# A change to a kernel

A Trainium2 kernel in Tile for eight cores. Each change is traced through the code before it is run; then its result is given, and at the end why.

## The inputs

From the reference program:

~~~python
D_MODEL = 1024
BATCH = 1
SEQ = 512
DEPTH = 1
HEAD_DIM = 64
Q_BLOCK = 128
NORM_EPS = 1e-6
REL_BUCKETS = 32
REL_MAX_DIST = 2048
A_HEADS = 8
A_IDX_HEADS = 4
A_IDX_DIM = 64
A_TOPK_MAX = 256
B_HEADS = 8
B_KV_HEADS = 2
B_GROUP = B_HEADS // B_KV_HEADS
B_CMP_LEN = 32
B_CMP_STRIDE = 16
B_SEL_LEN = 64
B_SEL_TOPK_MAX = 16
B_WINDOW = 512
B_Q_BLOCK = 64
C_GROUPS = ((128, 1), (512, 4), (2048, 16))
C_HEADS_PER_GROUP = 4
C_HEADS = C_HEADS_PER_GROUP * len(C_GROUPS)
C_PAD = 2048
REL_HEADS = A_HEADS + B_HEADS + C_HEADS
D_FF = ((8 * D_MODEL + 3 * 256 - 1) // (3 * 256)) * 256
IN_SIZES = (
    A_HEADS * HEAD_DIM,
    HEAD_DIM,
    HEAD_DIM,
    A_IDX_HEADS * A_IDX_DIM,
    A_IDX_DIM,
    A_IDX_HEADS,
    B_HEADS * HEAD_DIM,
    6 * B_KV_HEADS * HEAD_DIM,
    3 * B_HEADS,
    3 * C_HEADS * HEAD_DIM,
    3 * D_MODEL,
)
IN_TOTAL = sum(IN_SIZES)
kernel_name = "hybrid_dsa_nsa_dilated_gated_block"
_gather_rows = jax.vmap(lambda a, i: a[i])
def setup_float32(seed: int = 0) -> dict:
    key = jax.random.key(0)
    ks = jax.random.split(key, 14)
    def nrm(k, shape, scale):
        return jax.random.normal(k, shape, jnp.float32) * scale
    return {
        "x": nrm(ks[0], (BATCH, SEQ, D_MODEL), 1.0),
        "norm1_g": 1.0 + nrm(ks[1], (DEPTH, D_MODEL), 0.1),
        "norm2_g": 1.0 + nrm(ks[2], (DEPTH, D_MODEL), 0.1),
        "w_in": nrm(ks[3], (DEPTH, D_MODEL, IN_TOTAL), D_MODEL ** -0.5),
        "qk_norm_g": 1.0 + nrm(ks[4], (DEPTH, 6, HEAD_DIM), 0.1),
        "nsa_cmp_pos": nrm(ks[5], (DEPTH, 2, B_CMP_LEN, HEAD_DIM), 0.5),
        "nsa_cmp_w": nrm(ks[6], (DEPTH, 2, B_CMP_LEN, HEAD_DIM, HEAD_DIM), (B_CMP_LEN * HEAD_DIM) ** -0.5),
        "w_branch_a": nrm(ks[7], (DEPTH, A_HEADS * HEAD_DIM, D_MODEL), (A_HEADS * HEAD_DIM) ** -0.5),
        "w_branch_b": nrm(ks[8], (DEPTH, B_HEADS * HEAD_DIM, D_MODEL), (B_HEADS * HEAD_DIM) ** -0.5),
        "w_branch_c": nrm(ks[9], (DEPTH, C_HEADS_PER_GROUP * HEAD_DIM, D_MODEL), (C_HEADS_PER_GROUP * HEAD_DIM) ** -0.5),
        "w_out": nrm(ks[10], (DEPTH, D_MODEL, D_MODEL), D_MODEL ** -0.5),
        "w_ffn_in": nrm(ks[11], (DEPTH, D_MODEL, 2 * D_FF), D_MODEL ** -0.5),
        "w_ffn_out": nrm(ks[12], (DEPTH, D_FF, D_MODEL), D_FF ** -0.5),
        "rel_bias": nrm(ks[13], (REL_BUCKETS, REL_HEADS), 0.5),
    }
def setup_float32(seed=0):
    import zlib
    import numpy as np
    out = dict(_drawn_inputs(seed))
    spreads = {}
    factors = {}
    for name, (base, spread) in spreads.items():
        noise = np.random.default_rng([zlib.crc32(name.encode()), seed]).standard_normal(out[name].shape)
        drawn = base * np.exp(spread * noise) if base else spread * noise
        out[name] = jnp.asarray(drawn.astype(out[name].dtype))
    for name, factor in factors.items():
        out[name] = (out[name] * factor).astype(out[name].dtype)
    return out
def setup_inputs():
    return {k: jnp.asarray(v).astype(jnp.bfloat16) for k, v in setup_float32(0).items()}
~~~

## The kernel

This version passes the check below. Parts that the changes do not touch are left out, as marked.

~~~python
import math
import ml_dtypes
import numpy as np
import concourse.bass as bass
from concourse import mybir
A = mybir.AluOpType
F = mybir.ActivationFunctionType
AX = mybir.AxisListType
BF = mybir.dt.bfloat16
FP = mybir.dt.float32
NEG = -1e30
C8 = ("core_a", "core_b", "hbm")
# ... lines 13 to 36 left out
def _consts():
    bf = ml_dtypes.bfloat16
    p = np.arange(128)
    ident = np.eye(128)
    flip = ident[:, ::-1]
# ... lines 42 to 60 left out
    ct = np.zeros((128, 8, 8), np.float32)
# ... lines 62 to 73 left out
def kernel(tc, ins, outs):
# ... lines 75 to 84 left out
    scr = nc.dram_tensor("bias_scr", (5, 2176), BF)
    pid = nc.partition_id()
    groups = [list(range(8))]
    from contextlib import ExitStack
    es = ExitStack()
    with es:
        pool = es.enter_context(tc.sbuf_pool(name="sb", bufs=1))
        rot = es.enter_context(tc.sbuf_pool(name="rot", bufs=2))
        ps = es.enter_context(tc.psum_pool(name="ps", bufs=1))
        BUFS = {"S": 3, "mm": 2, "PT": 2, "O": 1}
        def pst(tag, shape=(128, 512), dt=FP):
            return ps.tile(list(shape), dt, tag=tag, bufs=BUFS[tag], name=tag)
        kvall = pool.tile([128, 8, 512], BF, name="kvall")
        cmpall = pool.tile([128, 8, 32], BF, name="cmpall")
# ... lines 99 to 107 left out
        every = [kvall, cmpall] + oAB + zall + x2all + ssall + pall + fall
        cc = es.enter_context(tc.collective(
            replica_groups=groups, shared_outs=[e[:] for e in every] + [mskall, oC], sems=16))
        sems = list(cc.sems)
        nsem = [0]
        def exch(dst, src, **kw):
            k = nsem[0]
            nsem[0] += 1
# ... lines 116 to 127 stand in the diff
        xt = pool.tile([128, 4, 1024], BF, name="xt", tag="big0")
# ... lines 129 to 140 stand in the diff
        nc.gpsimd.dma_start(out=ohc0[:], in_=ohc0_d[:, bass.ds(1 - par, 1024)])
        ct = pool.tile([128, 8], FP, name="ct")
        nc.gpsimd.dma_start(out=ct[:], in_=ct_d[:, bass.ds(pid * 8, 8)])
        posn = pool.tile([32, 128], BF, name="posn")
        kvsel = (pid > 1) * 1
# ... lines 146 to 153 stand in the diff
        flight = []
        def ld(dst, src, after=None):
            i = nc.sync.dma_start(out=dst, in_=src)
            if after is not None:
                tc.add_manual_dep(i.ins, after.ins.name, SYNC, reason="later load")
            if len(flight) >= 3:
                tc.add_manual_dep(i.ins, flight[-3].ins.name, SYNC, reason="loads in flight")
            flight.append(i)
            return i
        def wload(dst, off, n, after=None):
            ld(dst, w_in[0, :, bass.ds(off, n)].rearrange("(k p) c -> p k c", p=128), after)
# ... lines 165 to 171 left out
        kvoff = nc.s_assert_within(kvoff, 512, 2116, skip_runtime_bounds_check_because="the core index is 0 to 7")
        wload(w_t0[:], kvoff, 128)
        w_ak = wtile(128, "w_ak")
        wload(w_ak[:, :, 0:64], pid * 64, 64)
        wload(w_ak[:, :, 64:128], jj * 64 + C_K, 64)
# ... lines 177 to 185 left out
        w_bq = wtile(128, "w_bq")
        wload(w_bq[:, :, 0:64], pid * 64 + 964, 64)
        wcm = pool.tile([128, 32, 64], BF, name="wcm", tag="b2")
        for hh in range(2):
            ld(wcm[64 * hh:64 * hh + 64], ins["nsa_cmp_w"][0, bass.ds(kvsel, 1)].rearrange("k l d e -> d (k l) e"))
# ... lines 191 to 196 left out
        epst = pool.tile([128, 1], FP, name="epst")
        nc.vector.memset(epst[:], EPS)
        def fill(n, tag="O"):
            if n:
                t = pst(tag)
                for _ in range(n):
                    nc.tensor.matmul(t[:], ident, cA[:, 0:512], start=True, stop=True)
# ... lines 204 to 221 stand in the diff
            nc.scalar.activation(ss[:, i, 2:3], ss[:, i, 0:1], F.Ln, scale=1.0 / 1024, bias=ss[:, i, 1:2])
            nc.scalar.activation(ss[:, i, 2:3], ss[:, i, 2:3], F.Exp, scale=-0.5)
        def hnorm(i):
            nc.vector.tensor_scalar(hn[:, i, :], xt[:, i, :], ss[:, i, 2:3], None, A.mult)
            for k in range(8):
                nc.tensor.transpose(tps[k // 2][:, k % 2, 128 * i:128 * i + 128], hn[:, i, 128 * k:128 * k + 128], ident)
        def hevac(k, c):
            d, t = hT[:, k, c], tps[k // 2][:, k % 2, c]
            if k % 2:
                nc.vector.tensor_scalar(d, t, g1f[:, k:k + 1], None, A.mult)
            else:
                nc.scalar.activation(d, t, F.Copy, scale=g1f[:, k:k + 1])
        vrow = pool.tile([5, 2176], BF, name="vrow", tag="b3")
        def vmm(src, n, tag):
            bp = pst(tag)
            nc.tensor.matmul(bp[0:5, 0:n], relc[:], src, start=True, stop=True)
            return bp
        stats(0)
        stats(1)
        hnorm(0)
# ... lines 242 to 247 stand in the diff
        hnorm(2)
        lo, hi = slice(0, 256), slice(256, 512)
        for k in range(4):
            hevac(k, lo)
        fill(2)
        hnorm(3)
        for k in range(4, 8):
            hevac(k, lo)
# ... lines 256 to 264 stand in the diff
        def full(k):
            return hT[:, k, :]
        def mine(k):
            return hT[:, k, bass.ds(pid * 64, 64)]
        def parity(k):
            return hT[:, k, bass.ds(par, 256, step=2)]
        class Norm:
            def __init__(self, src, dst, gain, n, p0=0, p1=128, expscale=-0.5, perm=False):
                self.__dict__.update(locals())
            def sq_(self):
                p0, p1, n = self.p0, self.p1, self.n
                self.sq = rot.tile([128, 512], BF, name="sq")
                nc.scalar.activation(self.sq[p0:p1, 0:n], self.src, F.Square)
            def ms_(self):
# ... lines 279 to 285 stand in the diff
                p0, p1, n = self.p0, self.p1, self.n
                def view(a):
                    return a.rearrange("p (v b) -> p b v", b=2) if self.perm else a
                if isinstance(self.dst, tuple):
                    for hh, d in enumerate(self.dst):
                        sl = slice(64 * hh, 64 * hh + 64)
# ... lines 292 to 297 stand in the diff
        nc.gpsimd.dma_start(out=stc[:], in_=st_d[:, :])
        selg = pool.tile([128, 64], BF, name="selg")
        nc.gpsimd.dma_start(out=selg[:], in_=cA_d[:, bass.ds(gg * 64, 64)])
# ... lines 301 to 306 stand in the diff
            (nc.vector.tensor_copy if n_ % 2 else nc.scalar.copy)(vrow[:, o:o + n], bp[0:5, 0:n])
        ikT = pool.tile([128, 512], BF, name="ikT")
        nc.scalar.copy(ikT[:], t1[:])
        iqp = pst("O")
        for p_ in range(2):
            proj(iqp[:, 64 * p_:64 * p_ + 64], lambda k, p_=p_: w_idx[:, k, 128 * p_:128 * p_ + 128], mine)
        iqT = pool.tile([128, 128], BF, name="iqT")
        nc.vector.tensor_copy(iqT[:], iqp[:, 0:128])
        iwp = pst("PT")
        for k in range(8):
            nc.tensor.matmul(iwp[0:64, 0:4], mine(k), w_idx[:, k, 320:324], start=(k == 0), stop=(k == 7))
        vlast = vmm(ohs[:, 1024:1152], 128, "PT")
        iw = pool.tile([64, 4], FP, name="iw")
        nc.vector.tensor_copy(iw[:], iwp[0:64, 0:4])
        nc.vector.tensor_copy(vrow[:, 1024:1152], vlast[0:5, 0:128])
        nc.gpsimd.dma_start(out=scr[:, :], in_=vrow[:])
# ... lines 323 to 328 stand in the diff
        sps = [pst("S"), pst("S"), pst("S"), pst("O")]
        for p_ in range(2):
            for e in range(2):
                r_ = slice(64 * e, 64 * e + 64)
                nc.tensor.matmul(sps[2 * p_ + e][0:64, :], iqT[r_, 64 * p_:64 * p_ + 64], ikT[r_, :], start=True, stop=True)
        N0.sq_()
        rls = [rot.tile([64, 512], BF, name="rl", bufs=4) for _ in range(4)]
        for p_ in range(2):
# ... lines 337 to 345 stand in the diff
        proj(ak[:], lambda k: w_ak[:, k, :], full, range(6, 8))
        kv_done = N0.out_()
# ... lines 348 to 366 stand in the diff
        st = pool.tile([64, 16], FP, name="st")
        cand = bs[:, 3:4]
        def bis0():
            nc.vector.tensor_reduce(bs[:, 0:1], sraw[:], AX.X, A.max)
            nc.vector.tensor_reduce(bs[:, 1:2], sraw[:], AX.X, A.min)
            nc.vector.tensor_tensor(sc[:], sraw[:], imask[:], A.add)
            nc.vector.tensor_tensor(bs[:, 2:3], bs[:, 0:1], bs[:, 1:2], A.subtract)
            nc.vector.tensor_scalar(bs[:, 2:3], bs[:, 2:3], 1.02, 1e-30, A.mult, A.add)
            nc.vector.tensor_scalar(st[:], stc[0:64, :], bs[:, 2:3], None, A.mult)
            nc.vector.tensor_tensor(cand, bs[:, 1:2], st[:, 0:1], A.add)
        nbis = [0]
        def bis(n):
            for _ in range(n):
                it = nbis[0]
                if it == NBIS:
                    return
                nbis[0] += 1
                nc.vector.tensor_scalar(jk[:], sc[:], cand, 0.0, A.is_ge, A.add, accum_out=bs[:, 4:5])
                nc.vector.tensor_scalar(bs[:, 5:6], bs[:, 4:5], 128.0, 0.5, A.is_ge, A.subtract)
                nc.vector.scalar_tensor_tensor(cand, bs[:, 5:6], st[:, it:it + 1], cand, A.mult, A.add)
        def bisend():
            bis(NBIS)
            nc.vector.tensor_tensor(bs[:, 6:7], cand, st[:, NBIS:NBIS + 1], A.add)
            nc.vector.tensor_tensor(bs[:, 7:8], cand, st[:, NBIS:NBIS + 1], A.subtract)
            gehi = pool.tile([64, 512], BF, name="gehi")
            tie = pool.tile([64, 512], BF, name="tie")
            cum = pool.tile([64, 512], FP, name="cum", tag="b4")
            nc.vector.tensor_scalar(gehi[:], sc[:], bs[:, 6:7], 0.0, A.is_ge, A.add, accum_out=bs[:, 4:5])
            nc.vector.tensor_scalar(tie[:], sc[:], bs[:, 7:8], None, A.is_ge)
            nc.vector.tensor_tensor(tie[:], tie[:], gehi[:], A.subtract)
            nc.vector.tensor_tensor_scan(cum[:], tie[:], tie[:], bs[:, 4:5], A.add, A.max)
            nc.vector.scalar_tensor_tensor(tie[:], cum[:], 128.5, tie[:], A.is_le, A.mult)
            nc.vector.tensor_tensor(gehi[:], gehi[:], tie[:], A.add)
            msk = pool.tile([64, 512], BF, name="msk")
# ... lines 401 to 414 stand in the diff
        w_ab = pool.tile([128, 8, 128], BF, name="w_ab")
        ld(w_ab[0:64], ins["w_branch_a"][0].rearrange("(r p) c -> p r c", p=64))
        ld(w_ab[64:128], ins["w_branch_b"][0].rearrange("(r p) c -> p r c", p=64))
        w_c = pool.tile([128, 4, 128], BF, name="w_c")
        ld(w_c[64:128], ins["w_branch_c"][0].rearrange("(r p) c -> p r c", p=64))
        w_o = pool.tile([128, 8, 128], BF, name="w_o")
        ld(w_o[:], ins["w_out"][0].rearrange("(r p) c -> p r c", p=128))
        xs = pool.tile([128, 4, 128], BF, name="xs")
        ld(xs[:], x[0, :, bass.ds(pid * 128, 128)].rearrange("(i p) c -> p i c", p=128))
        w_fi = pool.tile([128, 8, 704], BF, name="w_fi", tag="big0")
        for u in range(2):
            ld(w_fi[:, :, 352 * u:352 * u + 352],
               ins["w_ffn_in"][0, :, bass.ds(pid * 352 + 2816 * u, 352)].rearrange("(k p) c -> p k c", p=128))
        w_fo = pool.tile([128, 3, 1024], BF, name="w_fo", tag="b2")
        ld(w_fo[:, 0:2], ins["w_ffn_out"][0, 0:256].rearrange("(k p) c -> p k c", p=128))
        ld(w_fo[0:96, 2], ins["w_ffn_out"][0, 256:352])
# ... lines 431 to 442 stand in the diff
        p1 = pst("S")
        proj(p1[:, 0:256], lambda k: w_p1[:, k, :], parity)
        N1 = Norm(p1[:, 0:256], q10T[:], gn[:, 2:3], 256, perm=True)
        N1.sq_()
        NA.ms_()
        p2 = pst("S")
        proj(p2[:, 0:256], lambda k: w_p2[:, k, :], parity)
# ... lines 450 to 463 stand in the diff
        NB = Norm(bq[:], bqT[:], gn[:, 1:2], 512)
        NB.sq_()
        N3.ms_()
        bis(2)
        N2.out_()
        cps = [pst("mm"), pst("O")]
        for l in range(32):
            for g in range(2):
                r_ = slice(64 * g, 64 * g + 64)
# ... lines 473 to 482 stand in the diff
        vp = pst("S")
        for i in range(4):
            for k in range(8):
                nc.tensor.matmul(vp[:, 128 * i:128 * i + 67], hT[:, k, 128 * i:128 * i + 128], w_v0[:, k, 0:67], start=(k == 0), stop=(k == 7))
        for g in range(2):
            r_ = slice(64 * g, 64 * g + 64)
            nc.vector.tensor_copy(cmc[r_], cps[g][r_, 32:33])
            nc.vector.tensor_scalar(cmf[r_, 0:31], cps[g][r_, 0:31], cmc[r_], None, A.add)
        NC = Norm(cmf[:, 0:31], cmt[:, 0:31], gn[:, 5:6], 31, expscale=ct[:, 6:7])
# ... lines 492 to 494 left out
        nc.vector.tensor_copy(v0[:], vpv[:, :, 0:64])
        nc.scalar.activation(bg[:], vpv[:, :, 64:67], F.Exp, scale=-1.0)
        NC.ms_()
        v12 = pool.tile([128, 2, 128], BF, name="v12")
        vq = pst("S")
        for b in range(2):
            for k in range(8):
                nc.tensor.matmul(vq[:, 128 * b:128 * b + 128], hT[:, k, bass.ds(par + 2 * b, 128, step=4)], w_v12[:, k, :], start=(k == 0), stop=(k == 7))
        bis(1)
        NC.out_()
        exch(cmpall[:], cmt[:], repeat="R p f -> S p R f")
        nc.scalar.preload_act_table_set("exp_and_others")
        nc.vector.tensor_scalar(bg[:], bg[:], 1.0, None, A.add)
        nc.vector.reciprocal(bg[:], bg[:])
        nc.vector.tensor_copy(v12[:].rearrange("p b c -> p (b c)"), vq[:, 0:256])
        vab = pool.tile([128, 4, 3, 64], BF, name="vab")
        vc = pool.tile([32, 64], BF, name="vc")
        gates = pool.tile([128, 3, 512], BF, name="gates")
# ... lines 513 to 566 stand in the diff
        def oslot(rows, fresh):
            def get():
                if fresh:
                    otile[0] = pst("O")
                return otile[0][rows, 0:128]
            return get
        L, H = slice(0, 64), slice(64, 128)
        def qkC(b):
            def f():
                s0 = pst("S")
                nc.tensor.matmul(s0[:], flip, tbC0[:, b, :], start=True, stop=False)
                nc.tensor.matmul(s0[:], q10T[64:128, b, :], k0T[64:128, :], start=False, stop=True)
                s1 = pst("S")
# ... lines 580 to 600 stand in the diff
                sp = pst("S")
                nc.tensor.matmul(sp[:, 0:W], flip, tbA[:, 512 - W:512], start=True, stop=False)
                if i:
# ... lines 604 to 610 stand in the diff
                nc.vector.tensor_copy(ocT[:, b, :], o)
                if b == 1:
                    exch(oC, ocT[:].rearrange("p b v -> p (b v)"), repeat="R p f -> S p R f")
            return f
        def postAB(i, rows, send):
            def f(o):
                nc.vector.tensor_copy(oab[i // 2][rows, 128 * (i % 2):128 * (i % 2) + 128], o)
                if send:
# ... lines 619 to 626 stand in the diff
            def f():
                mp = pst("mm")
                proj(mp[:], lambda k: w_mix[:, k, m, :], full)
                nc.scalar.activation(gates[:, m, :], mp[:], F.Tanh, scale=0.5)
                nc.vector.tensor_scalar(gates[:, m, :], gates[:, m, :], 0.5, 0.5, A.mult, A.add)
            return f
        def values():
            vt = pst("mm")
            nc.tensor.matmul(vt[0:31, 0:64], cmpall[:, 2, 0:31], selg[:], start=True, stop=True)
            nc.vector.tensor_copy(vc[0:31, :], vt[0:31, 0:64])
            for half in range(2):
                vt = pst("mm")
                for ii in range(2):
                    i = 2 * half + ii
                    for n_, (slot, sel) in enumerate(((0, ident[:, 64:128]), (4, selg[:]), (6, selg[:]))):
                        o_ = (ii * 3 + n_) * 64
                        nc.tensor.matmul(vt[:, o_:o_ + 64], kvall[:, slot, 128 * i:128 * i + 128], sel, start=True, stop=True)
                nc.vector.tensor_copy(vab[:, 2 * half:2 * half + 2].rearrange("p i n c -> p (i n c)"), vt[:, 0:384])
        x2b = pool.tile([128, 512], BF, name="x2b")
        x2g = pool.tile([128, 512], BF, name="x2g")
        def branch(h):
            def f():
                yc = pst("mm")
                for pi in range(2):
                    dst = yc[:, 256:512].rearrange("p (v b q) -> p q b v", b=2, q=2)[:, pi]
                    for j in range(4):
                        nc.tensor.matmul(dst, w_c[64:128, j, :],
                                         oC[:, 2 * j + pi, :].rearrange("p (b v) -> p b v", b=2)[:, :, 64 * h:64 * h + 64],
                                         start=(j == 0), stop=(j == 3))
                ya = pst("mm")
                for r in range(8):
                    nc.tensor.matmul(yc[:, 0:256], w_ab[64:128, r, :], oAB[h][64:128, r, :], start=(r == 0), stop=(r == 7))
                    nc.tensor.matmul(ya[:, 0:256], w_ab[0:64, r, :], oAB[h][0:64, r, :], start=(r == 0), stop=(r == 7))
                zt = rot.tile([128, 3, 256], BF, name="zt")
                c = slice(256 * h, 256 * h + 256)
                nc.vector.tensor_tensor(zt[:, 1:3, :], yc[:].rearrange("p (m t) -> p m t", m=2), gates[:, 1:3, c], A.mult)
                nc.vector.tensor_tensor(zt[:, 0, :], ya[:, 0:256], gates[:, 0, c], A.mult)
                nc.vector.tensor_tensor(zt[:, 1, :], zt[:, 1, :], zt[:, 2, :], A.add)
                nc.vector.tensor_tensor(zt[:, 0, :], zt[:, 0, :], zt[:, 1, :], A.add)
                exch(zall[h][:], zt[:, 0, :], repeat="R p f -> S p R f")
            return f
        def wout(h):
            def f():
                c = slice(256 * h, 256 * h + 256)
                x2p = pst("mm")
                for r in range(8):
                    nc.tensor.matmul(x2p[:, 0:256], w_o[:, r, :], zall[h][:, r, :], start=(r == 0), stop=False)
                for i in range(2):
                    nc.tensor.matmul(x2p[:, 128 * i:128 * i + 128], xs[:, 2 * h + i, :], ident, start=False, stop=(i == 1))
                nc.vector.tensor_scalar(x2g[:, c], x2p[:, 0:256], g2f, None, A.mult)
                exch(x2all[h][:], x2g[:, c], repeat="R p f -> S p R f")
                sq2 = rot.tile([128, 256], BF, name="sq2")
                nc.scalar.activation(sq2[:], x2p[:, 0:256], F.Square)
                nc.scalar.copy(x2b[:, c], x2p[:, 0:256])
                ssp = pst("mm")
                nc.tensor.matmul(ssp[0:1, 0:256], ones[:, 0:1], sq2[:], start=True, stop=True)
                ssr = rot.tile([1, 512], BF, name="ssr")
                nc.vector.tensor_copy(ssr[:, 0:256], ssp[0:1, 0:256])
                nc.vector.tensor_tensor(ssr[:, 256:512], ssp[0:1, 0:256], ssr[:, 0:256], A.subtract)
                exch(ssall[h][:], ssr[:], repeat="R p f -> S (R p) f")
            return f
# ... lines 688 to 711 left out
        def ffn_out(h):
            part = pool.tile([128, 8, 256], BF, name=f"part{h}", tag=f"part{h}")
            for s2_ in range(4):
                fp = pst("mm" if s2_ % 2 else "PT")
                for q_ in range(2):
                    s_ = 2 * s2_ + q_
                    for m in range(3):
                        mw = 128 if m < 2 else 96
                        nc.tensor.matmul(fp[:, 256 * q_:256 * q_ + 256], w_fo[0:mw, m, 128 * s_:128 * s_ + 128], act[h][0:mw, m, :],
# ... lines 721 to 724 left out
                else:
                    nc.scalar.copy(d, fp[:])
            exch(pall[h][:], part[:], rearrange="R p S f -> S p R f")
        def final(h):
            fin = rot.tile([128, 2, 128], BF, name="fin")
            fps = pst("mm")
            for a in range(2):
                dst = fps[:, 128 * a:128 * a + 128]
                nc.tensor.matmul(dst, x2b[:, 256 * h + 128 * a:256 * h + 128 * a + 128], ident, start=True, stop=False)
                for r in range(8):
                    nc.tensor.matmul(dst, pall[h][:, r, 128 * a:128 * a + 128], ident, start=False, stop=(r == 7))
            nc.vector.tensor_copy(fin[:].rearrange("p a d -> p (a d)"), fps[:, 0:256])
            exch(fall[h][:], fin[:], repeat="R p a d -> S p a R d")
        def store(h):
            for a in range(2):
                (nc.sync if a == 0 else nc.scalar).dma_start(
                    out=out[0, 256 * h + 128 * a:256 * h + 128 * a + 128, :], in_=fall[h][:, a].rearrange("p r d -> p (r d)"))
        mskbox = []
# ... lines 743 to 771 stand in the diff
        g_ = [ffn_in(0, 0), ffn_in(0, 1)]
        ffn_act(0, 0, g_[0])
        branch(1)()
        g_.append(ffn_in(0, 2))
        ffn_act(0, 1, g_[1])
        ffn_act(0, 2, g_[2])
        wout(1)()
        ffn_out(0)
        nc.scalar.preload_act_table_set("natural_log_exp_and_others")
        scale2(1)
        nc.scalar.preload_act_table(F.Silu)
        g_ = [ffn_in(1, 0), ffn_in(1, 1)]
        ffn_act(1, 0, g_[0])
        g_.append(ffn_in(1, 2))
# ... lines 786 to 792 left out
~~~

## The check

Each version is built for the chip and then run in the instruction-level simulator with its race detector on. The run must end, and the outputs must be finite and agree with the reference within bounds. A version can fail by a data race, a semaphore race, a deadlock, NaN or inf, wrong values, a read of memory that it has not written, or a refusal by the build. The simulator fills memory that was never written with NaN and refuses most reads of bytes that still belong to an earlier tile. Tile gives a tile its slot at its first write; tiles of one tag take their slots in the order in which the code first writes them, while other ready work may be reordered; a deadlock over slots is found when the kernel is built.

## Change 1, to the kernel above

~~~diff
--- before.py
+++ after.py
@@ -116,12 +116,12 @@
             cc.remote_dma_broadcast_einops(dst, src, remote_sem=sems[k], **kw)
             cc.wait_inc(sems[k], 16, acquire=[dst])
         es.enter_context(tc.manual_schedule())
-        nc.scalar.preload_act_table_set("natural_log_exp_and_others")
         par = pid % 2
         jj = pid // 2
         gg = pid // 4
         cA = pool.tile([128, 768], BF, name="cA")
         nc.scalar.dma_start(out=cA[:], in_=cA_d[:, :])
+        nc.scalar.preload_act_table_set("natural_log_exp_and_others")
         ident, flip, blk, ones = (cA[:, 128 * i:128 * i + 128] for i in range(4))
         selhi = cA[:, 512:640]
         cmask = cA[:, 640:768].rearrange("p (i n) -> p i n", i=4)
@@ -129,12 +129,14 @@
         for i in range(4):
             nc.sync.dma_start(out=xt[:, i, :], in_=x[0, 128 * i:128 * i + 128, :])
         gr = pool.tile([15, 128], BF, name="gr")
-        nc.scalar.dma_start(out=gr[0:8, :], in_=ins["norm1_g"][0].rearrange("(k p) -> k p", p=128))
+        nc.sync.dma_start(out=gr[0:8, :], in_=ins["norm1_g"][0].rearrange("(k p) -> k p", p=128))
         for hh in range(2):
-            nc.scalar.dma_start(out=gr[8:14, 64 * hh:64 * hh + 64], in_=ins["qk_norm_g"][0])
-        nc.scalar.dma_start(out=gr[14:15, :], in_=ins["norm2_g"][:, :])
+            nc.sync.dma_start(out=gr[8:14, 64 * hh:64 * hh + 64], in_=ins["qk_norm_g"][0])
+        nc.sync.dma_start(out=gr[14:15, :], in_=ins["norm2_g"][:, :])
         rel = pool.tile([32, 28], BF, name="rel")
-        nc.scalar.dma_start(out=rel[:], in_=ins["rel_bias"][:, :])
+        nc.gpsimd.dma_start(out=rel[:], in_=ins["rel_bias"][:, :])
+        relc = pool.tile([33, 5], BF, name="relc")
+        nc.gpsimd.memset(relc[:], 1.0)
         ohs = pool.tile([33, 1152], BF, name="ohs", tag="b4")
         nc.gpsimd.dma_start(out=ohs[:], in_=ohs_d[:, :])
         ohc0 = pool.tile([33, 1024], BF, name="ohc0", tag="b5")
@@ -146,8 +148,6 @@
         for hh in range(2):
             nc.gpsimd.dma_start(out=posn[:, 64 * hh:64 * hh + 64],
                                 in_=ins["nsa_cmp_pos"][0, bass.ds(kvsel, 1)].rearrange("k l d -> (k l) d"))
-        relc = pool.tile([33, 5], BF, name="relc")
-        nc.gpsimd.memset(relc[:], 1.0)
         nc.gpsimd.tensor_copy(relc[0:32, 0:2], rel[:, bass.ds(pid, 2, step=8)])
         nc.gpsimd.tensor_copy(relc[0:32, 2:5], rel[:, bass.ds(jj + 16, 3, step=4)])
         SYNC = mybir.DependencyInfo(mybir.DependencyClass.Sync, mybir.DependencyReason.DATA)
@@ -204,18 +204,19 @@
         hT = pool.tile([128, 8, 512], BF, name="hT")
         hn = pool.tile([128, 4, 1024], BF, name="hn", tag="big1")
         ss = pool.tile([128, 4, 3], FP, name="ss")
-        gp = pst("PT")
-        nc.tensor.matmul(gp[:, 0:15], gr[:], ident[0:15, 0:15], start=True, stop=True)
-        nc.tensor.matmul(gp[:, 16:48], posn[:], ident[0:32, 0:32], start=True, stop=True)
         gall = pool.tile([128, 15], FP, name="gall")
-        nc.vector.tensor_copy(gall[:], gp[:, 0:15])
         kvx = pool.tile([128, 544], BF, name="kvx")
-        nc.vector.tensor_copy(kvx[:, 512:544], gp[:, 16:48])
         g1f, qkf, g2f = gall[:, 0:8], gall[:, 8:14], gall[:, 14:15]
+        def small():
+            gp = pst("PT")
+            nc.tensor.matmul(gp[:, 0:15], gr[:], ident[0:15, 0:15], start=True, stop=True)
+            nc.tensor.matmul(gp[:, 16:48], posn[:], ident[0:32, 0:32], start=True, stop=True)
+            nc.vector.tensor_copy(gall[:], gp[:, 0:15])
+            nc.vector.tensor_copy(kvx[:, 512:544], gp[:, 16:48])
         fill(5)
         tps = [pst("mm" if kk < 2 else "S", (128, 2, 512), BF) for kk in range(4)]
         def stats(i):
-            junk = rot.tile([128, 1024], BF, name="junk")
+            junk = rot.tile([128, 1024], BF, name="junk", tag="ri")
             nc.scalar.activation(junk[:, 0:512], xt[:, i, 0:512], F.Square, accum_out=ss[:, i, 0:1])
             nc.vector.scalar_tensor_tensor(junk[:, 512:], xt[:, i, 512:], 1.0, xt[:, i, 512:], A.mult, A.mult, accum_out=ss[:, i, 1:2])
             nc.vector.tensor_scalar(ss[:, i, 1:2], ss[:, i, 1:2], 1.0 / 1024, EPS, A.mult, A.add)
@@ -242,6 +243,7 @@
         fill(1)
         stats(2)
         hnorm(1)
+        small()
         vm = [(0, vmm(ohs[:, 0:512], 512, "PT"), 512), (512, vmm(ohs[:, 512:1024], 512, "PT"), 512),
               (1152, vmm(ohc0[:, 0:512], 512, "S"), 512)]
         stats(3)
@@ -256,9 +258,6 @@
         for k in range(8):
             hevac(k, hi)
         vm.append((1664, vmm(ohc0[:, 512:1024], 512, "O"), 512))
-        gn = pool.tile([128, 6], FP, name="gn")
-        nc.vector.tensor_scalar(gn[:, 0:1], qkf[:, 1:2], ct[:, 0:1], ct[:, 2:3], A.mult, A.add)
-        nc.vector.scalar_tensor_tensor(gn[:, 0:1], qkf[:, 3:4], ct[:, 1:2], gn[:, 0:1], A.mult, A.add)
         def proj(dst, w, rhs_of_k, ks=range(8)):
             for k in ks:
                 nc.tensor.matmul(dst, w(k), rhs_of_k(k), start=(k == 0), stop=(k == 7))
@@ -279,7 +278,7 @@
                 p0, p1, n = self.p0, self.p1, self.n
                 self.ms = pst("PT")
                 nc.tensor.matmul(self.ms[p0:p1, 0:n], blk[p0:p1, p0:p1], self.sq[p0:p1, 0:n], start=True, stop=True)
-                self.ri = rot.tile([128, 512], FP, name="ri")
+                self.ri = rot.tile([128, 512], FP, name="ri", tag="ri")
                 nc.scalar.activation(self.ri[p0:p1, 0:n], self.ms[p0:p1, 0:n], F.Ln, bias=epst[p0:p1])
                 nc.scalar.activation(self.ri[p0:p1, 0:n], self.ri[p0:p1, 0:n], F.Exp, scale=self.expscale)
             def out_(self):
@@ -292,6 +291,17 @@
                         nc.vector.scalar_tensor_tensor(d, view(self.src[sl]), self.gain[sl], view(self.ri[sl, 0:n]), A.mult, A.mult)
                 else:
                     return nc.vector.scalar_tensor_tensor(self.dst, view(self.src), self.gain, view(self.ri[p0:p1, 0:n]), A.mult, A.mult)
+        gn = pool.tile([128, 6], FP, name="gn")
+        nc.vector.tensor_scalar(gn[:, 0:1], qkf[:, 1:2], ct[:, 0:1], ct[:, 2:3], A.mult, A.add)
+        nc.vector.scalar_tensor_tensor(gn[:, 0:1], qkf[:, 3:4], ct[:, 1:2], gn[:, 0:1], A.mult, A.add)
+        nc.vector.tensor_scalar(gn[:, 2:3], qkf[:, 4:5], 0.125, None, A.mult)
+        nc.vector.tensor_scalar(gn[0:64, 3:4], qkf[0:64, 0:1], 0.125, None, A.mult)
+        nc.vector.tensor_copy(gn[64:128, 3:4], qkf[64:128, 5:6])
+        nc.vector.tensor_copy(gn[0:64, 4:5], qkf[0:64, 5:6])
+        nc.vector.tensor_copy(gn[64:128, 4:5], gn[64:128, 2:3])
+        nc.vector.tensor_tensor(gn[:, 1:2], qkf[:, 2:3], ct[:, 4:5], A.mult)
+        nc.vector.tensor_scalar(gn[:, 5:6], qkf[:, 3:4], 1.0, ct[:, 5:6], A.subtract, A.mult)
+        nc.vector.tensor_scalar(gn[:, 5:6], gn[:, 5:6], 1.0, None, A.add)
         imask = pool.tile([64, 512], BF, name="imask")
         nc.gpsimd.dma_start(out=imask[:], in_=im_d[:, bass.ds(448 - pid * 64, 512)])
         stc = pool.tile([128, 16], FP, name="stc")
@@ -301,6 +311,12 @@
         w_ik = wtile(128, "w_ik")
         for hh in range(2):
             nc.gpsimd.tensor_copy(w_ik[:, :, 64 * hh:64 * hh + 64], w_idx[:, :, 256:320])
+        k1z = pool.tile([128, 2, 128], BF, name="k1z")
+        q2z = pool.tile([128, 2, 128], BF, name="q2z")
+        k2T = pool.tile([128, 2, 128], BF, name="k2T")
+        cmt = pool.tile([128, 32], BF, name="cmt")
+        for z_ in (k1z[64:128], q2z[0:64], k2T[0:64], cmt[:]):
+            nc.gpsimd.memset(z_, 0.0)
         t1 = pst("mm")
         proj(t1[:], lambda k: w_ik[:, k, :], full)
         for n_, (o, bp, n) in enumerate(vm):
@@ -323,6 +339,19 @@
         dgw = pool.tile([64, 2, 64], BF, name="dgw")
         for p_ in range(2):
             nc.vector.tensor_scalar(dgw[:, p_], ident[0:64, 0:64], iw[:, 2 * p_:2 * p_ + 1], None, A.mult)
+        nc.gpsimd.tensor_copy(w_bq[:, :, 64:128], w_bq[:, :, 0:64])
+        def skew(dst, row, off, step, n):
+            nc.gpsimd.dma_start(out=dst, in_=bass.AP(tensor=scr, offset=row * 2176 + off, ap=[[step, 128], [1, n]]))
+        tbA = pool.tile([128, 512], BF, name="tbA")
+        tbB = pool.tile([128, 512], BF, name="tbB")
+        tbC0 = pool.tile([128, 2, 512], BF, name="tbC0")
+        tbC12 = pool.tile([128, 256], BF, name="tbC12")
+        for b in range(2):
+            skew(tbC0[:, b, :], 2, 1152 + 2 - 2 * b, 4, 512)
+        skew(tbC12[:, 0:128], 3, 640, 1, 128)
+        skew(tbC12[:, 128:256], 4, 896, 1, 128)
+        skew(tbB[:], 1, 0, 1, 512)
+        skew(tbA[:], 0, 0, 1, 512)
         t0 = pst("mm")
         proj(t0[:], lambda k: w_t0[:, k, :], full)
         N0 = Norm(t0[:], kvx[:, 0:512], gn[:, 0:1], 512, expscale=ct[:, 3:4])
@@ -337,9 +366,9 @@
             nc.scalar.activation(rls[2 * p_][:], sps[2 * p_][0:64, :], F.Relu)
             nc.vector.tensor_scalar(rls[2 * p_ + 1][:], sps[2 * p_ + 1][0:64, :], 0.0, iw[:, 2 * p_ + 1:2 * p_ + 2], A.max, A.mult)
         ak = pst("mm")
-        proj(ak[:], lambda k: w_ak[:, k, :], full, range(0, 4))
+        proj(ak[:], lambda k: w_ak[:, k, :], full, range(0, 3))
         N0.ms_()
-        proj(ak[:], lambda k: w_ak[:, k, :], full, range(4, 6))
+        proj(ak[:], lambda k: w_ak[:, k, :], full, range(3, 6))
         scp = pst("O")
         for n_, h in enumerate((0, 1, 2, 3)):
             nc.tensor.matmul(scp[0:64, :], dgw[:, h // 2] if h % 2 == 0 else ident[0:64, 0:64], rls[h][:], start=(n_ == 0), stop=(n_ == 3))
@@ -348,19 +377,6 @@
         exch(kvall[:], kvx[:, 0:512], repeat="R p f -> S p R f")
         sraw = pool.tile([64, 512], BF, name="sraw")
         nc.scalar.copy(sraw[:], scp[0:64, :])
-        def skew(dst, row, off, step, n):
-            nc.gpsimd.dma_start(out=dst, in_=bass.AP(tensor=scr, offset=row * 2176 + off, ap=[[step, 128], [1, n]]))
-        tbA = pool.tile([128, 512], BF, name="tbA")
-        tbB = pool.tile([128, 512], BF, name="tbB")
-        tbC0 = pool.tile([128, 2, 512], BF, name="tbC0")
-        tbC12 = pool.tile([128, 256], BF, name="tbC12")
-        for b in range(2):
-            skew(tbC0[:, b, :], 2, 1152 + 2 - 2 * b, 4, 512)
-        skew(tbC12[:, 0:128], 3, 640, 1, 128)
-        skew(tbC12[:, 128:256], 4, 896, 1, 128)
-        skew(tbB[:], 1, 0, 1, 512)
-        skew(tbA[:], 0, 0, 1, 512)
-        nc.gpsimd.tensor_copy(w_bq[:, :, 64:128], w_bq[:, :, 0:64])
         bs = pool.tile([64, 8], FP, name="bs")
         jk = pool.tile([64, 512], BF, name="jk")
         sc = pool.tile([64, 512], BF, name="sc")
@@ -401,14 +417,6 @@
             nc.vector.tensor_scalar(msk[:], gehi[:], 1.0, 1e30, A.subtract, A.mult)
             return msk
         bis0()
-        nc.vector.tensor_scalar(gn[:, 2:3], qkf[:, 4:5], 0.125, None, A.mult)
-        nc.vector.tensor_scalar(gn[0:64, 3:4], qkf[0:64, 0:1], 0.125, None, A.mult)
-        nc.vector.tensor_copy(gn[64:128, 3:4], qkf[64:128, 5:6])
-        nc.vector.tensor_copy(gn[0:64, 4:5], qkf[0:64, 5:6])
-        nc.vector.tensor_copy(gn[64:128, 4:5], gn[64:128, 2:3])
-        nc.vector.tensor_tensor(gn[:, 1:2], qkf[:, 2:3], ct[:, 4:5], A.mult)
-        nc.vector.tensor_scalar(gn[:, 5:6], qkf[:, 3:4], 1.0, ct[:, 5:6], A.subtract, A.mult)
-        nc.vector.tensor_scalar(gn[:, 5:6], gn[:, 5:6], 1.0, None, A.add)
         w_mix = pool.tile([128, 8, 3, 128], BF, name="w_mix")
         for m in range(3):
             wload(w_mix[:, :, m, :], pid * 128 + 4572 + 1024 * m, 128, kv_done)
@@ -431,12 +439,6 @@
         aqk = pool.tile([128, 512], BF, name="aqk")
         aqT, k0T = aqk[0:64], aqk
         q10T = pool.tile([128, 2, 128], BF, name="q10T")
-        k1z = pool.tile([128, 2, 128], BF, name="k1z")
-        nc.gpsimd.memset(k1z[64:128], 0.0)
-        q2z = pool.tile([128, 2, 128], BF, name="q2z")
-        nc.gpsimd.memset(q2z[0:64], 0.0)
-        k2T = pool.tile([128, 2, 128], BF, name="k2T")
-        nc.gpsimd.memset(k2T[0:64], 0.0)
         bqT = pool.tile([128, 512], BF, name="bqT")
         NA = Norm(ak[:], aqk[:], gn[:, 3:4], 512)
         NA.sq_()
@@ -450,14 +452,14 @@
         N2 = Norm(p2[:, 0:256], (k1z[0:64], q2z[64:128]), gn[:, 4:5], 256, perm=True)
         N2.sq_()
         N1.ms_()
-        bis(1)
+        bis(2)
         NA.out_()
         p3 = pst("S")
         proj(p3[:, 0:256], lambda k: w_k2[:, k, :], parity)
         N3 = Norm(p3[64:128, 0:256], k2T[64:128], qkf[64:128, 5:6], 256, 64, 128, perm=True)
         N3.sq_()
         N2.ms_()
-        bis(1)
+        bis(2)
         N1.out_()
         bq = pst("mm")
         proj(bq[:], lambda k: w_bq[:, k, :], full)
@@ -473,10 +475,8 @@
                 nc.tensor.matmul(cps[g][r_, 0:33], wcm[r_, l, :], kvx[r_, bass.ds(l, 33, step=16)], start=(l == 0), stop=(l == 31))
         cmc = pool.tile([128, 1], FP, name="cmc")
         cmf = pool.tile([128, 32], FP, name="cmf")
-        cmt = pool.tile([128, 32], BF, name="cmt")
-        nc.gpsimd.memset(cmt[:], 0.0)
         NB.ms_()
-        bis(1)
+        bis(2)
         N3.out_()
         v0 = pool.tile([128, 4, 64], BF, name="v0")
         bg = pool.tile([128, 4, 3], FP, name="bg")
@@ -513,54 +513,66 @@
         ocT = pool.tile([64, 2, 128], BF, name="ocT")
         oab = [pool.tile([128, 256], BF, name=f"oab{h}") for h in range(2)]
         class Unit:
-            def __init__(self, qk, o, first=True, last=True, clamp=False, gate=None, post=None):
+            def __init__(self, qk, o, joint=False, gates=None, pre=None, first=True, last=True, post=None):
                 self.__dict__.update(locals())
             def s1(self):
-                self.p = self.qk()
+                self.banks = self.qk()
             def s2(self):
-                nm = self.nm = rot.tile([128, 8], FP, name="nm", bufs=4)
-                for n_, (sp, w, bw, vs) in enumerate(self.p):
-                    nc.vector.tensor_reduce(nm[:, n_:n_ + 1], sp, AX.X, A.max, negate=True)
-                if len(self.p) == 2:
+                nm = self.nm = rot.tile([128, 8], FP, name="nm", bufs=5)
+                n_ = 0
+                for bank, ent in self.banks:
+                    w = ent[0][1]
+                    nc.vector.tensor_reduce(nm[:, n_:n_ + len(ent)], bank.rearrange("p (e w) -> p e w", w=w), AX.X, A.max, negate=True)
+                    n_ += len(ent)
+                if self.joint:
                     nc.vector.tensor_tensor(nm[:, 0:1], nm[:, 0:1], nm[:, 1:2], A.min)
-                if self.clamp:
-                    nc.vector.tensor_scalar(nm[:, 0:1], nm[:, 0:1], 1e29, None, A.min)
+                n_ = 0
                 self.P = []
-                for n_, (sp, w, bw, vs) in enumerate(self.p):
+                for bank, ent in self.banks:
                     P = rot.tile([128, 512], BF, name="P", bufs=4)
-                    nc.scalar.activation(P[:, 0:w], sp, F.Exp, bias=nm[:, 0:1], accum_out=nm[:, 2 + n_:3 + n_])
+                    for c, w, vs in ent:
+                        m = 0 if self.joint else n_
+                        nc.scalar.activation(P[:, c:c + w], bank[:, c:c + w], F.Exp, bias=nm[:, m:m + 1], accum_out=nm[:, 4 + n_:5 + n_])
+                        n_ += 1
                     self.P.append(P)
             def s2b(self):
                 nm = self.nm
-                if len(self.p) == 2:
-                    nc.vector.tensor_tensor(nm[:, 2:3], nm[:, 2:3], nm[:, 3:4], A.add)
-                if self.clamp:
-                    nc.vector.tensor_scalar(nm[:, 2:3], nm[:, 2:3], 1e-30, None, A.max)
-                nc.vector.reciprocal(nm[:, 4:5], nm[:, 2:3])
-                self.dg = rot.tile([128, 128], BF, name="dg", bufs=4)
-                if self.gate is None:
-                    nc.vector.tensor_scalar(self.dg[:], ident, nm[:, 4:5], None, A.mult)
-                else:
-                    nc.vector.tensor_scalar(self.dg[:], ident, nm[:, 4:5], self.gate, A.mult, A.mult)
+                n_ = sum(len(ent) for _, ent in self.banks)
+                if self.joint:
+                    nc.vector.tensor_tensor(nm[:, 4:5], nm[:, 4:5], nm[:, 5:6], A.add)
+                    n_ = 1
+                self.dg = []
+                for m in range(n_):
+                    dg = rot.tile([128, 128], BF, name="dg", bufs=4)
+                    if self.gates is None:
+                        nc.gpsimd.tensor_scalar(dg[:], ident, nm[:, 4 + m:5 + m], None, A.divide)
+                    else:
+                        nc.gpsimd.tensor_scalar(dg[:], ident, nm[:, 4 + m:5 + m], self.gates[m], A.divide, A.mult)
+                    self.dg.append(dg)
             def s3(self):
                 self.pts = []
-                for P, (sp, w, bw, vs) in zip(self.P, self.p):
-                    nb = (w + bw - 1) // bw
+                n_ = 0
+                for P, (bank, ent) in zip(self.P, self.banks):
                     pt = pst("PT")
-                    for s_ in range(nb):
-                        nc.tensor.matmul(pt[0:bw, 128 * s_:128 * s_ + 128], P[:, bw * s_:bw * s_ + bw], self.dg[:], start=True, stop=True)
+                    tot = 0
+                    for c, w, vs in ent:
+                        for s_ in range(c // 128, (c + w) // 128):
+                            nc.tensor.matmul(pt[:, 128 * s_:128 * s_ + 128], P[:, 128 * s_:128 * s_ + 128],
+                                             self.dg[0 if self.joint else n_][:], start=True, stop=True)
+                        n_ += 1
+                        tot = c + w
                     pts = rot.tile([128, 512], BF, name="pts", bufs=4)
-                    nc.scalar.copy(pts[0:bw, 0:128 * nb], pt[0:bw, 0:128 * nb])
-                    self.pts.append((pts, nb))
+                    nc.scalar.copy(pts[:, 0:tot], pt[:, 0:tot])
+                    self.pts.append(pts)
             def s4(self):
                 o = self.o()
-                n_all = sum(nb for _, nb in self.pts)
-                n_ = 0
-                for (pts, nb), (sp, w, bw, vs) in zip(self.pts, self.p):
-                    for s_ in range(nb):
-                        nc.tensor.matmul(o, vs(s_), pts[0:bw, 128 * s_:128 * s_ + 128],
-                                         start=(self.first and n_ == 0), stop=(self.last and n_ == n_all - 1))
-                        n_ += 1
+                mms = list(self.pre) if self.pre else []
+                for pts, (bank, ent) in zip(self.pts, self.banks):
+                    for c, w, vs in ent:
+                        for s_ in range(w // 128):
+                            mms.append((vs(s_), pts[:, c + 128 * s_:c + 128 * s_ + 128]))
+                for n_, (l_, r_) in enumerate(mms):
+                    nc.tensor.matmul(o, l_, r_, start=(self.first and n_ == 0), stop=(self.last and n_ == len(mms) - 1))
                 if self.post:
                     self.post(o)
         otile = [None]
@@ -580,21 +592,41 @@
                 nc.tensor.matmul(s1[:, 0:256], flip, tbC12[:], start=True, stop=False)
                 nc.tensor.matmul(s1[:, 0:128], q10T[:, b, :], k1z[:, b, :], start=False, stop=False)
                 nc.tensor.matmul(s1[:, 128:256], q2z[:, b, :], k2T[:, b, :], start=False, stop=True)
-                return [(s0[:], 512, 128, lambda s: v0[:, s, :]), (s1[:, 0:256], 256, 128, lambda s: v12[:, b, 64 * s:64 * s + 64])]
+                return [(s0[:], [(0, 512, lambda s: v0[:, s, :])]), (s1[:, 0:256], [(0, 256, lambda s: v12[:, b, 64 * s:64 * s + 64])])]
             return f
-        def qkB(i, n_):
+        def qkB(i, ns):
             q = bqT[:, 128 * i:128 * i + 128]
             W = 128 * (i + 1)
             def f():
                 sp = pst("S")
-                if n_ == 0:
-                    nc.tensor.matmul(sp[:, 0:31], ident, cmask[:, i, 0:31], start=True, stop=False)
-                    nc.tensor.matmul(sp[:, 0:31], q, cmpall[:, 1, 0:31], start=False, stop=True)
-                    return [(sp[:, 0:31], 31, 31, lambda s: vc[0:31, :])]
-                nc.tensor.matmul(sp[:, 0:W], flip, tbB[:, 512 - W:512], start=True, stop=False)
-                nc.tensor.matmul(sp[:, 0:W], q, kvall[:, 1 + 2 * n_, 0:W], start=False, stop=True)
-                return [(sp[:, 0:W], W, 128, lambda s: vab[:, s, n_, :])]
+                for e, n_ in enumerate(ns):
+                    d = sp[:, W * e:W * e + W]
+                    nc.tensor.matmul(d, flip, tbB[:, 512 - W:512], start=True, stop=False)
+                    nc.tensor.matmul(d, q, kvall[:, 1 + 2 * n_, 0:W], start=False, stop=True)
+                return [(sp[:, 0:W * len(ns)], [(W * e, W, lambda s, n_=n_: vab[:, s, n_, :]) for e, n_ in enumerate(ns)])]
             return f
+        cmP = pool.tile([128, 4, 32], BF, name="cmP")
+        cmp_pts = pool.tile([32, 4, 128], BF, name="cmp_pts")
+        cmn = pool.tile([128, 8], FP, name="cmn")
+        def cmp1():
+            sp = pst("S")
+            for i in range(4):
+                d = sp[:, 32 * i:32 * i + 31]
+                nc.tensor.matmul(d, ident, cmask[:, i, 0:31], start=True, stop=False)
+                nc.tensor.matmul(d, bqT[:, 128 * i:128 * i + 128], cmpall[:, 1, 0:31], start=False, stop=True)
+            spv = sp[:, 0:128].rearrange("p (i n) -> p i n", i=4)[:, :, 0:31]
+            nc.vector.tensor_reduce(cmn[:, 0:4], spv, AX.X, A.max, negate=True)
+            nc.vector.tensor_scalar(cmn[:, 0:4], cmn[:, 0:4], 1e29, None, A.min)
+            for i in range(4):
+                nc.scalar.activation(cmP[:, i, 0:31], spv[:, i, :], F.Exp, bias=cmn[:, i:i + 1], accum_out=cmn[:, 4 + i:5 + i])
+        def cmp2():
+            nc.vector.tensor_scalar(cmn[:, 4:8], cmn[:, 4:8], 1e-30, None, A.max)
+            pt = pst("PT")
+            for i in range(4):
+                dg = rot.tile([128, 128], BF, name="dg", bufs=4)
+                nc.gpsimd.tensor_scalar(dg[:], ident, cmn[:, 4 + i:5 + i], bg[:, i, 0:1], A.divide, A.mult)
+                nc.tensor.matmul(pt[0:31, 128 * i:128 * i + 128], cmP[:, i, 0:31], dg[:], start=True, stop=True)
+            nc.scalar.copy(cmp_pts[0:31].rearrange("p i t -> p (i t)"), pt[0:31, :])
         def qkA(i):
             W = 128 * (i + 1)
             def f():
@@ -604,7 +636,7 @@
                     nc.tensor.matmul(sp[:, 0:W], ident[0:64, :], mskall[:, 2 * i, 0:W], start=False, stop=False)
                     nc.tensor.matmul(sp[:, 0:W], selhi[0:64, :], mskall[:, 2 * i + 1, 0:W], start=False, stop=False)
                 nc.tensor.matmul(sp[:, 0:W], aqT[:, 128 * i:128 * i + 128], kvall[0:64, 0, 0:W], start=False, stop=True)
-                return [(sp[:, 0:W], W, 128, lambda s: vab[:, s, 0, :])]
+                return [(sp[:, 0:W], [(0, W, lambda s: vab[:, s, 0, :])])]
             return f
         def postC(b):
             def f(o):
@@ -619,8 +651,12 @@
                     exch(oAB[i // 2][:], oab[i // 2][:], repeat="R p f -> S p R f")
             return f
         def unitsB(i):
-            return [Unit(qkB(i, n_), oslot(H, n_ == 0), first=n_ == 0, last=n_ == 2, clamp=n_ == 0, gate=bg[:, i, n_:n_ + 1],
-                         post=postAB(i, H, False) if n_ == 2 else None) for n_ in range(3)]
+            pre = [(vc[0:31, :], cmp_pts[0:31, i, :])]
+            post = postAB(i, H, False)
+            if i < 2:
+                return [Unit(qkB(i, (1, 2)), oslot(H, True), gates=[bg[:, i, 1:2], bg[:, i, 2:3]], pre=pre, post=post)]
+            return [Unit(qkB(i, (1,)), oslot(H, True), gates=[bg[:, i, 1:2]], pre=pre, last=False),
+                    Unit(qkB(i, (2,)), oslot(H, False), gates=[bg[:, i, 2:3]], first=False, post=post)]
         def unitA(i):
             return [Unit(qkA(i), oslot(L, True), post=postAB(i, L, i % 2 == 1))]
         def mix(m):
@@ -743,29 +779,26 @@
         def finish_mask():
             msk = bisend()
             exch(mskall, msk[:], repeat="R p f -> S p R f")
-        U = [Unit(qkC(b), oslot(L, True), post=postC(b)) for b in range(2)]
+        U = [Unit(qkC(b), oslot(L, True), joint=True, post=postC(b)) for b in range(2)]
         U += unitsB(0) + unitsB(1)
         U += unitA(0) + unitA(1)
         U += unitsB(2) + unitsB(3) + unitA(2) + unitA(3)
-        hooks = {0: [lambda: bis(1), mix(0)], 1: [lambda: bis(2), values], 2: [lambda: bis(2), mix(1)], 3: [lambda: bis(2)],
-                 4: [mix(2), finish_mask], 12: [branch(0)], 15: [wout(0)]}
-        for k_ in (0, 1):
-            U[k_].s1()
-        U[0].s2()
-        U[0].s2b()
-        for n in range(len(U)):
-            if n + 2 < len(U):
-                U[n + 2].s1()
-            if n + 1 < len(U):
-                U[n + 1].s2()
-            U[n].s3()
+        hooks = {-1: [mix(0), lambda: bis(1)], 0: [values, cmp1, lambda: bis(1)], 1: [mix(1), cmp2, finish_mask], 2: [mix(2)],
+                 8: [branch(0)], 11: [wout(0)]}
+        NU = len(U)
+        for n in range(-3, NU + 1):
+            if 0 <= n + 3 < NU:
+                U[n + 3].s1()
+            if 0 <= n + 2 < NU:
+                U[n + 2].s2()
+            if 0 <= n < NU:
+                U[n].s3()
             for f in hooks.get(n, []):
                 f()
-            if n + 1 < len(U):
+            if 0 <= n + 1 < NU:
                 U[n + 1].s2b()
-            if n >= 1:
+            if 0 <= n - 1 < NU:
                 U[n - 1].s4()
-        U[-1].s4()
         nc.scalar.preload_act_table_set("natural_log_exp_and_others")
         scale2(0)
         nc.scalar.preload_act_table(F.Silu)
~~~

### Trace

1. Hunks in order.
   - The ACT table preload moves behind the `cA` load.
   - The `gr` loads go to SP, and `rel` goes to the Pool queue. The `relc` memset moves up.
   - `gp` moves into `small()` (tag PT). `junk` joins tag "ri". The `gn` columns are all computed after `Norm`.
   - The memsets of `k1z`, `q2z`, `k2T` and `cmt` move up. The `w_bq` copy and the skew loads move up.
   - `ak` splits 3/3/2, and the `bis` counts change.
   - `Unit` is rewritten around banks and entries, with `dg` on Pool by `A.divide`. `qkB` can pack two entries, two branches of one head, into one bank.
   - `cmp1`/`cmp2` are new (S, PT, `dg`). The unit list has 12 entries and the loop runs from -3 to 12 with new hooks.

2. Start-up. Does anything read `gall` before `small()` writes it? Its views `g1f, qkf, g2f` are only slices. `hnorm(0)` and `hnorm(1)` use `ss`. The first reader is `hevac(k, lo)`, after `small()`. `kvx[:, 512:544]` is read only by the `cps` matmuls, far later. PT has two slots: `gp`, `vm[0]`, then `vm[1]` on `gp`'s slot once the two DVE copies have read it. Those copies wait only on earlier PE work.

3. Tag "ri". `junk` is 1024 x 2 = 2048 bytes and `ri` is 512 x 4 = 2048 bytes, with two slots. All four `junk` tiles are written before any `ri`, and nobody reads them. The norms hold at most two `ri` at once: in `N1.ms_()`, `NA.out_()`, `N2.ms_()`, `N1.out_()` the third waits for `NA.out_()`, which needs no later PE work. The shared tag frees 4096 bytes, while `cmP` (256), `cmp_pts` (1024), `cmn` (32) and one more `nm` slot (32) add 1344, so space shrinks.

4. `gn`. Each column is written in the moved block, including `gn[64:128, 4:5]` from `gn[64:128, 2:3]`, which stands two lines above it. The first reader, `N0.out_()`, is later. The early memsets cover `k1z[64:128]`, `q2z[0:64]`, `k2T[0:64]` and all of `cmt`. The norm outputs fill the other halves, and `NC.out_` writes `cmt` columns 0 to 30 afterwards.

5. Skew loads. They read `scr` soon after `nc.gpsimd.dma_start(out=scr[:, :], in_=vrow[:])`. Does one queue suffice? The Trainium skill's DMA page says a later DMA on the same queue can read stale data, and only the completion semaphore orders the two. Between the pair in the old text stand one exchange and computations, none of which is shown waiting for the `scr` write. The order therefore has to come from Tile's dependency on DRAM tensor `scr`, which both accesses name. That dependency holds at the new place as well. The `w_bq` copy ahead of them waits for its load; the `wtile` definition is left out.

6. S banks (3). U0 takes 0, 1. U1 takes 2, then 0, whose release is `U[0].s2`, later in the text. That PE wait needs only DVE and ACT work on banks already filled. U2 takes 1 (after U0.s2), U3 takes 2 (after U1.s2), `cmp1` takes 0 (after U1.s2), U4 takes 1, U5 takes 2, U6 takes 0. Each release lies on earlier DVE/ACT work.

7. P tiles (4). U0 holds 0, 1 and U1 holds 2, 3. At n=0 `U[2].s2()` wants slot 0, but its reader `U[0].s3()` is written after it. Is this a cycle? ACT waits for PE in U0.s3. PE reaches it behind U3.s1, whose bank needs U1.s2, earlier on ACT. U0.s3 also needs `dg` from U0.s2b at n=-1, fed by U0.s2's sums. Its two PT slots are free, so no ACT copy is required first. The chain ends. Then U3 takes slot 1, U4 slot 2, U5 slot 3 and U6 slot 0, each read a turn before.

8. `dg` (4). U0 has 0, U1 has 1. `cmp2` at n=1 takes 2, 3, 0, 1; slots 0 and 1 were read by U0.s3 (n=0) and U1.s3 (n=1, before the hook). U2.s2b takes 2, 3 after the first two `cmp2` matmuls. U3.s2b takes 0, 1 at n=2. `pts`: U0 and U1 fill four; U2.s3 at n=2 follows U0.s4 at n=1.

9. Operands of the new Pool instruction. `ident`, `nm`, `cmn`, `bg` and `dg` are all in SBUF, so the ban on PSUM does not bite. Both pointer scalars are fp32. The Trainium skill does not say whether Pool takes a divide here, so that legality stays a residual risk. Where every compressed key is masked, the sum is clamped to 1e-30, so `dg` is about 1e30 times the gate, finite in bf16, and meets P = 0.

10. Arithmetic of `Unit`. C: two banks, one entry each, `joint`: minimum of `nm` 0 and 1, sums in 4 and 5 added, one `dg`. B1: W=256, entries at c=0 and 256; `s3` runs blocks 0..1 with `dg[0]` and 2..3 with `dg[1]`; `s4` pairs `pts[:, 256 + 128 * s_]` with `vab[:, s, 2, :]`. The lambda binds `n_=n_`. B2, last middle case: W=384, one entry per unit, three blocks.

11. PSUM bits. `qkB` and `cmp1` put several start groups in one bank. The PSUM page says `first_mm` clears the bank's bits but not its data. Each group closes before the next starts, so earlier columns survive. In `cmp1` column 31 of each block is unwritten, but `spv` ends in `[:, :, 0:31]`, and only `cmP[:, i, 0:31]` is used. B2: U6 leaves its group open at n=7 and U7 adds at n=8; `branch(0)` between them uses only mm, so the O bank is undisturbed.

12. Order of results. `values` (n=0) and `cmp2` (n=1) precede U2.s4 at n=3, which reads `vc` and `cmp_pts`. `finish_mask` at n=1 precedes U5.s1 at n=2, the first reader of `mskall`; U4 has i=0 and skips it. `branch(0)` at n=8 follows U1.s4 (n=2, `oC`) and U5.s4 (n=6, `oAB[0]`). U11.s4 runs at n=12, the loop's last trip.

13. Exchanges: kv, cmp, msk, oC and twelve more, 16 in all. The order now has msk ahead of oC, alike on each core. Pool sends need earlier `dg` tiles only, so moving `dg` to Pool adds no circular wait.

14. No fault was found. The riskiest new access is `U[2].s2()` writing P slot 0 ahead of its last reader in the text, closed by `U[0].s3()` needing nothing later from ACT. The Pool divide and the unseen tracking of `scr` remain as doubt. The forecast is a pass; a build refusal would be the likeliest alternative.

Verdict before the run: it passes the check (chance of passing: 77 in 100).

### Result

The version was refused by the build.

~~~text
AssertionError: tensor_scalar on nc.gpsimd: op0=divide and op1=bypass must each be one of bypass, add, subtract, mult, max, min, is_equal, is_gt, is_ge, is_le, is_lt, the Pool engine's TENSOR_SCALAR op set (neuron-cc: NCC_IXCG966 "Instruction engine check failed (Pool)"; a bit-vector op pair is a Vector-engine-only form there, NCC_IBIR766). not_equal and the bit-vector ops run on nc.vector.tensor_scalar; divide, pow, mod and abs_max on neither engine's tensor_scalar
~~~

## Why change 1 failed

Another version passed the same check. Against the failing version:

~~~diff
--- before.py
+++ after.py
@@ -541,13 +541,14 @@
                 if self.joint:
                     nc.vector.tensor_tensor(nm[:, 4:5], nm[:, 4:5], nm[:, 5:6], A.add)
                     n_ = 1
+                nc.vector.reciprocal(nm[:, 4:4 + n_], nm[:, 4:4 + n_])
                 self.dg = []
                 for m in range(n_):
                     dg = rot.tile([128, 128], BF, name="dg", bufs=4)
                     if self.gates is None:
-                        nc.gpsimd.tensor_scalar(dg[:], ident, nm[:, 4 + m:5 + m], None, A.divide)
+                        nc.gpsimd.tensor_scalar(dg[:], ident, nm[:, 4 + m:5 + m], None, A.mult)
                     else:
-                        nc.gpsimd.tensor_scalar(dg[:], ident, nm[:, 4 + m:5 + m], self.gates[m], A.divide, A.mult)
+                        nc.gpsimd.tensor_scalar(dg[:], ident, nm[:, 4 + m:5 + m], self.gates[m], A.mult, A.mult)
                     self.dg.append(dg)
             def s3(self):
                 self.pts = []
@@ -621,10 +622,11 @@
                 nc.scalar.activation(cmP[:, i, 0:31], spv[:, i, :], F.Exp, bias=cmn[:, i:i + 1], accum_out=cmn[:, 4 + i:5 + i])
         def cmp2():
             nc.vector.tensor_scalar(cmn[:, 4:8], cmn[:, 4:8], 1e-30, None, A.max)
+            nc.vector.reciprocal(cmn[:, 4:8], cmn[:, 4:8])
             pt = pst("PT")
             for i in range(4):
                 dg = rot.tile([128, 128], BF, name="dg", bufs=4)
-                nc.gpsimd.tensor_scalar(dg[:], ident, cmn[:, 4 + i:5 + i], bg[:, i, 0:1], A.divide, A.mult)
+                nc.gpsimd.tensor_scalar(dg[:], ident, cmn[:, 4 + i:5 + i], bg[:, i, 0:1], A.mult, A.mult)
                 nc.tensor.matmul(pt[0:31, 128 * i:128 * i + 128], cmP[:, i, 0:31], dg[:], start=True, stop=True)
             nc.scalar.copy(cmp_pts[0:31].rearrange("p i t -> p (i t)"), pt[0:31, :])
         def qkA(i):
~~~

The build refuses an ALU operation that Pool's `tensor_scalar` does not take. The change moves the `dg` scaling from `nc.vector.tensor_scalar` to `nc.gpsimd.tensor_scalar` and replaces the old `nc.vector.reciprocal(nm[:, 4:5], nm[:, 2:3])` plus `A.mult` by `A.divide`.

The message reports `op0=divide` with `op1=bypass`. Only `nc.gpsimd.tensor_scalar(dg[:], ident, nm[:, 4 + m:5 + m], None, A.divide)` has no second op. It runs where `self.gates is None`, as for the two C units. The first is met at n=-1, when the loop calls `U[n + 1].s2b()` for unit 0.

The deciding rule comes from the message: Pool's set is bypass, add, subtract, mult, max, min and five comparisons, and divide belongs to neither engine's `tensor_scalar`. The gated form in `s2b` and the one in `cmp2`, both `A.divide, A.mult`, break the same rule later.

The repair adds `nc.vector.reciprocal` on `nm[:, 4:4 + n_]` and on `cmn[:, 4:8]`, and makes each first op `A.mult`. That is a cure: the same quotient up to rounding, from allowed operations. In `cmp2` the clamp to 1e-30 precedes the reciprocal, so it stays finite. In the earlier passing kernel the division was a Vector reciprocal and the scaling a Vector multiply.

On a chip. The build refuses this version, so no program exists and nothing reaches a chip.

The trace in hindsight. Step 9 stood at the fault and left it open. It checked that the operands of the new Pool instruction were in SBUF and its pointer scalars fp32, then wrote of the divide that its legality "stays a residual risk". Step 14 then ranked `U[2].s2()` above it as the riskiest access.

The forecast of a pass took for granted that Pool's `tensor_scalar` accepts a divide, which nothing printed shows. The diff gave the warning: the removed text did the division as `nc.vector.reciprocal` followed by `A.mult`, and `A.divide` appears nowhere else in the printed code. The three divides are all new, and all are on a changed engine. The doubt was not closed as safe and deserved far more weight than a pass at 77.

The slot, bank and exchange counts of steps 3, 6, 7, 8, 12 and 13 recount correctly, and no second fault was named. Two details of the trace are wrong without consequence. In step 4 the write of `gn[:, 2:3]` stands four lines above its use for `gn[64:128, 4:5]`, not two. In step 7 the P slots that U5 and U6 take were read two turns before, not one, which only loosens the wait.

To carry over. When a change moves a `tensor_scalar` to another engine or swaps its op, check each ALU op against that engine's own set as well as the memory and dtype of its operands. A removed `reciprocal` replaced by a divide operand is such a place.
